# Two-layer transformer trunk with four mixing branches and a gated feed-forward

A Trainium2 kernel in Tile, and a series of changes to it. Each change is traced through the code, then its result is given.

The kernel runs two layers, each with two attention branches, a convolution branch and a retention branch that are merged, projected and followed by a feed-forward in three groups of pairs. Every large product is three F32R matmuls on split high and low parts in `mm3`, accumulated in one of eight PSUM banks that `bank` and `free` hand out. While the kernel is built, `Flow` steps Python generators in an order set by a clock model, so attention, norm chains, weight splits and ada products are issued between the matmuls of the main line. SBUF temporaries share tag `t` with `NT` slots, and weights pass through the tags `raw`, `wh` and `wl`. Dependencies tracked per tile order the engines, and a tile waits for a slot of its tag at its first write.

## The inputs

The reference program's inputs, by name, type and shape:

~~~text
x: float32 [1, 256, 1024]
c: float32 [1, 1024]
ctx: float32 [1, 256, 1024]
c_ctx: float32 [1024]
ada_w: float32 [2, 1024, 6144]
ada_b: float32 [2, 6144]
norm_g: float32 [2, 4, 1024]
w_in: float32 [2, 1024, 8192]
a_dw: float32 [2, 31, 512]
a_dw_b: float32 [2, 512]
a_ln_g: float32 [2, 512]
a_ln_b: float32 [2, 512]
b_sink: float32 [2, 8]
c_decay_logit: float32 [2, 2, 4]
c_gn_g: float32 [2, 512]
d_qn_g: float32 [2, 64]
d_kn_g: float32 [2, 64]
w_br: float32 [2, 4, 512, 1024]
w_o: float32 [2, 1024, 1024]
f_up: float32 [2, 1024, 5632]
f_dw: float32 [2, 3, 5632]
f_dw_b: float32 [2, 5632]
f_down: float32 [2, 2816, 1024]
~~~

## The kernel

This version passes the check below. Parts that the changes do not touch are left out, as marked.

~~~python
from collections import deque
from contextlib import ExitStack
import concourse.bass as bass
import concourse.tile as tile
from concourse import mybir
from concourse._compat import with_exitstack
F32 = mybir.dt.float32
F32R = mybir.dt.float32r
AF = mybir.ActivationFunctionType
ALU = mybir.AluOpType
AX = mybir.AxisListType.X
D = 1024
KD = 8
T = 512
EPS = 1e-6
NPAIR = 22
FD_GROUPS = ((0, 8), (8, 8), (16, 6))
V_NORM, V_ADAB, V_ADW, V_ADB, V_ALG, V_ALB, V_FDW, V_FDB, V_END = 0, 32, 80, 204, 208, 212, 216, 348, 392
R_SINK, R_DEC, R_QN, R_KN, R_END = 0, 8, 16, 80, 144
MERGE_ORDER = (1, 3, 0, 2)
NT = 42
NRAW = 4
SIDE = 8
NW = 4
class Model:
    LAT = 0.25
    OWN = {"PE": 0.0, "DVE": 0.1, "ACT": 0.1, "POOL": 0.1, "DMA": 0.25}
    def __init__(self):
        self.clock = dict.fromkeys(("PE", "DVE", "ACT", "POOL", "DMA"), 0.0)
        self.wrote, self.read, self.before, self.by = {}, {}, {}, {}
    @staticmethod
    def span(ap):
        lo = ap.offset
        return lo, lo + sum((n - 1) * st for st, n in list(ap.ap)[1:])
    def at(self, table, ap):
        e = table.get(ap.name)
        if not e:
            return 0.0
        lo, hi = self.span(ap)
        return max((t for (a, b), t in e.items() if a <= hi and lo <= b), default=0.0)
    def ready(self, ap):
        return self.at(self.wrote, ap) + self.LAT
    def last(self, name):
        return max([0.0, *self.wrote.get(name, {}).values(), *self.read.get(name, {}).values()])
    def account(self, eng, us, outs, ins):
        t = self.clock[eng]
# ... lines 47 to 61 left out
def _size(ap):
    n = 1
    for x in ap.shape[1:]:
        n *= x
    return n
class Engine:
    def __init__(self, model, engine, name):
        self.m, self.e, self.n = model, engine, name
# ... lines 70 to 108 left out
class Flow:
    STREAMS = (("chain", 3.0), ("chain2", 3.0), ("pv", 2.0), ("main", 1.5), ("aux", 1.5), ("fill", 1.0))
    def __init__(self, model):
        self.m = model
        self.post = []
        self.q = {s: deque() for s, _ in self.STREAMS}
        self.wait = {}
        self.weights = None
        self.idle_work = deque()
    def now(self):
        return self.m.clock["PE"]
    def add(self, stream, *gens):
        self.q[stream].extend(gens)
    def after(self, gen):
        self.step(gen)
        if gen in self.wait:
            self.post.append(gen)
    def step(self, gen):
        try:
            self.wait[gen] = next(gen) or ()
            return True
        except StopIteration:
            self.wait.pop(gen, None)
            return False
    def there(self, gen, slack=0.1):
        t = self.now() + slack
        return all((x() if callable(x) else self.m.ready(x) <= t) for x in self.wait.get(gen, ()))
    def behind(self, us):
        t = self.now() + us
        return max(self.m.clock["DVE"], self.m.clock["ACT"]) > t
    def poll(self):
        did = False
        for g in list(self.post):
            if self.there(g):
                did = True
                if not self.step(g):
                    self.post.remove(g)
        if not self.behind(3.0) and self.weights():
            did = True
        for s, lim in self.STREAMS:
            q = self.q[s]
            for _ in range(2):
                if q and self.there(q[0]) and not self.behind(lim):
                    did = True
                    if not self.step(q[0]):
                        q.popleft()
        return did
    def until(self, cond):
        n = 0
        while not cond():
            n += 1
            if n > 20000:
                raise RuntimeError("nothing brings it about")
            if self.poll():
                continue
            if self.idle_work and self.there(self.idle_work[0]):
                if not self.step(self.idle_work[0]):
                    self.idle_work.popleft()
                continue
            self.m.clock["PE"] += 0.1
    def drain(self, *streams):
        self.until(lambda: not any(self.q[s] for s in streams))
    def flush(self):
        self.until(lambda: not self.post)
@with_exitstack
def trunk_kernel(
# ... lines 175 to 182 left out
    dist: bass.AP,
    ada_w: bass.AP,
    w_fm: bass.AP,
    w_tm: bass.AP,
# ... lines 187 to 192 left out
):
    nc = tc.nc
    PSUM = bass.MemoryType.PSUM
# ... lines 196 to 202 left out
    const = ctx.enter_context(tc.tile_pool(name="const", bufs=1))
    wp = ctx.enter_context(tc.tile_pool(name="wp", bufs=2))
    tp = ctx.enter_context(tc.tile_pool(name="tp", bufs=1))
    sp = ctx.enter_context(tc.tile_pool(name="sp", bufs=4))
    psp = ctx.enter_context(tc.tile_pool(name="psp", bufs=1, space=PSUM))
    order = {}
    def turn(t, tag, bufs):
        h = order.setdefault(tag, [])
        if len(h) >= bufs:
            model.before[t.name] = h[-bufs]
        h.append(t.name)
        return t
    def tmp(name, dt=F32):
        return tp.tile([128, 512], dt, tag="t", name=name, bufs=NT)
    def tmps(count, name, width, dt=F32):
        if width == 512:
            return [tmp(name, dt) for _ in range(count)]
        r = []
        for _ in range(count // 2):
            t = tmp(name, dt)
            r += [t[:, 0:256], t[:, 256:512]]
        return r
    def half_tmp(name):
        return turn(tp.tile([128, 256], F32, tag="q", name=name, bufs=4), "q", 4)
    def small(n, name, bufs=4):
        return sp.tile([128, n], F32, tag=f"{name}{n}", name=name, bufs=bufs)
    CAP = {"m": 4, "s": 4, "t": 2, "v": 1}
    used = dict.fromkeys(CAP, 0)
    bank_of, freed = {}, deque()
    def avail(tag, n=1):
        return lambda: used[tag] + n <= CAP[tag] and sum(used.values()) + n <= (8 if tag == "m" else SIDE)
    def bank(tag, name):
        if not avail(tag)():
            flow.until(avail(tag))
        used[tag] += 1
        t = psp.tile([128, 512], F32, tag="p", name=name, bufs=8)
        if len(bank_of) + len(freed) >= 8:
            model.before[t.name] = freed.popleft()
        bank_of[t.name] = tag
        return t
    def free(t):
        used[bank_of.pop(t.name)] -= 1
        freed.append(t.name)
    cT = const.tile([128, KD, 2], F32, name="cT")
    cst_sb = const.tile([128, 640], F32, name="cst_sb")
    vec_sb = const.tile([128, 2, V_END], F32, name="vec_sb")
    row_sb = const.tile([128, 2, R_END], F32, name="row_sb")
# ... lines 250 to 254 left out
    def load_x():
        xs[:] = [[], []]
        for s in range(2):
            for k in range(0, KD, 2):
                t = tmp("xs")
                dma.dma_start(out=t, in_=x_t[:, s, k:k + 2].rearrange("p k t -> p (k t)"))
                xs[s] += [t[:, 0:256], t[:, 256:512]]
    load_x()
    ident = cst_sb[:, 0:128]
    CC = cst_sb[:, 384:512].rearrange("p (t d) -> p t d", t=2)
    SS = cst_sb[:, 512:640].rearrange("p (t d) -> p t d", t=2)
    identr = const.tile([128, 128], F32R, name="identr")
    masks = const.tile([128, 2, 128], F32R, name="masks")
    ones = const.tile([128, 1], F32, name="ones")
    mhalf = const.tile([128, 16], F32, name="mhalf")
    cS = const.tile([128, KD, 32], F32, name="cS")
    cth = const.tile([128, KD, 2], F32, name="cth")
    hh = const.tile([128, KD, T], F32R, name="hh")
    hl = const.tile([128, KD, T], F32R, name="hl")
    ada = const.tile([128, 48, 2], F32, name="ada")
    gain = const.tile([128, 4, KD, 2], F32, name="gain")
    ada_next = const.tile([128, 16, 2], F32, name="ada_next")
    gain_next = const.tile([128, KD, 2], F32, name="gain_next")
    lgs, hdws, hlgs, nsinks, tabs = [], [], [], [], []
    def layer_tables(l):
        row = lambda off, n: row_sb[:, l, off:off + n]
        lg = const.tile([128, 8], F32, name=f"lg{l}")
        lt = const.tile([128, 8], F32, name=f"lt{l}")
        dec = row(R_DEC, 8)
        dve.tensor_scalar(out=lt, in0=dec, scalar1=-1.0, scalar2=None, op0=ALU.mult)
        dve.tensor_tensor(out=lt, in0=lt, in1=dec, op=ALU.min)
        act.activation(out=lt, in_=lt, func=AF.Exp)
        dve.tensor_scalar(out=lt, in0=lt, scalar1=1.0, scalar2=None, op0=ALU.add)
        lgs.append((lg, lt, dec))
        ns = const.tile([128, 8], F32, name=f"nsink{l}")
        dve.tensor_scalar(out=ns, in0=row(R_SINK, 8), scalar1=-1.0, scalar2=None, op0=ALU.mult)
        nsinks.append(ns)
        tb = {}
        for nm, off in (("q", R_QN), ("k", R_KN)):
            ct = const.tile([128, 2, 64], F32, name=f"cc{nm}{l}")
            stb = const.tile([128, 2, 64], F32, name=f"ss{nm}{l}")
# ... lines 296 to 304 left out
        hdw = const.tile([128, 124], F32, name=f"hdw{l}")
        dve.tensor_scalar(out=hdw, in0=vec_sb[:, l, V_ADW:V_ADW + 124], scalar1=0.5, scalar2=None, op0=ALU.mult)
        hdws.append(hdw)
        hlg = const.tile([128, 8], F32, name=f"hlg{l}")
        dve.tensor_scalar(out=hlg, in0=vec_sb[:, l, V_ALG:V_ALG + 8], scalar1=0.5, scalar2=None, op0=ALU.mult)
        hlgs.append(hlg)
    def finish_decays():
        for lg, lt, dec in lgs:
            act.activation(out=lt, in_=lt, func=AF.Ln)
        for lg, lt, dec in lgs:
            dve.scalar_tensor_tensor(out=lg, in0=dec, scalar=0.0, in1=lt, op0=ALU.min, op1=ALU.subtract)
# ... lines 316 to 325 left out
    act.copy(masks, cst_sb[:, 128:384].rearrange("p (t d) -> p t d", t=2))
    def high(src, hi, scale=None):
        if scale is None:
            act.copy(hi, src)
        else:
            act.activation(out=hi, in_=src, func=AF.Copy, scale=scale)
    def low(src, hi, lo, scale=None):
        if scale is None:
            dve.tensor_tensor(out=lo, in0=src, in1=hi.bitcast(F32), op=ALU.subtract)
        else:
            dve.scalar_tensor_tensor(
                out=lo, in0=src, scalar=scale, in1=hi.bitcast(F32), op0=ALU.mult, op1=ALU.subtract
            )
    def mm3(ps, sh, sl, mh, ml, start, stop):
        pe.matmul(ps, sh, mh, start=start, stop=False)
        pe.matmul(ps, sh, ml, start=False, stop=False)
        pe.matmul(ps, sl, mh, start=False, stop=stop)
    def chunks(ps_w, rh, rl, cs, nk, c0=0, pre=None):
        for k in range(nk):
            if pre:
                pre(k)
            for ps, w in ps_w:
                mm3(ps[:, cs], w[0][:, k, c0:c0 + 128], w[1][:, k, c0:c0 + 128], rh(k)[:, cs], rl(k)[:, cs],
                    k == 0, k == nk - 1)
                flow.poll()
    def rsqrt(out_, in_, n):
        pool.tensor_tensor(out=out_, in0=in_, in1=mhalf[:, :n], op=ALU.pow)
    def half(s):
        return slice(256 * s, 256 * s + 256)
    H = lambda k: hh[:, k, :]
    L = lambda k: hl[:, k, :]
    def plan_layer(l):
        full = l == 0
        tmg = lambda g: [(w_tm[l, g, i], 1024) for i in range(4)]
        fm = lambda c: [(w_fm[l, c], 1024)]
        a = []
        for c in range(4):
            a += fm(8 + c) + fm(4 + c)
        c_ = [p for c in range(4) for p in fm(c)] + tmg(3) + tmg(4)
        p = (tmg(1) + tmg(0) + a if full else a + tmg(1) + tmg(0)) + tmg(2)
        for n_, i in enumerate(MERGE_ORDER):
            if n_ == 2:
                p += c_
            for q in range(4):
                p += fm(12 + 8 * i + 2 * q) + [(w_br[l, i, q], 1024)] + fm(12 + 8 * i + 2 * q + 1)
        p += [(w_o[l, c], 1024) for c in range(8)]
        for gi, (p0, nk) in enumerate(FD_GROUPS):
            for k in range(nk):
                p += [(f_up[l, 2 * (p0 + k)], 1024), (f_up[l, 2 * (p0 + k) + 1], 1024)]
                if gi and k == 1:
                    p += [(f_d8[l, gi - 1, c], 1024) for c in range(8)]
        p += [(f_d6[l, c], 768) for c in range(8)]
        return p
# ... lines 379 to 381 left out
    def w_dma():
        j = pos["dma"]
        if j < len(plan):
            pos["dma"] += 1
            src, m = plan[j]
            raws[j] = turn(wp.tile([128, 1024], F32, tag="raw", name="raw", bufs=NRAW), "raw", NRAW)
            dma.dma_start(out=raws[j][:, :m], in_=src.rearrange("p k n -> p (k n)"))
    def split_gen():
        for j, (_, m) in enumerate(plan):
# ... lines 391 to 393 left out
            hi = turn(wp.tile([128, 1024], F32R, tag="wh", name="wh", bufs=NW), "wh", NW)
            lo = turn(wp.tile([128, 1024], F32R, tag="wl", name="wl", bufs=NW), "wl", NW)
# ... lines 396 to 409 left out
    def split_step():
        did = False
        for _ in range(2):
            if splitter in flow.wait and flow.there(splitter, 0.3):
                flow.step(splitter)
                did = True
        return did
    flow.weights = split_step
    def take(k):
        j = pos["take"]
        pos["take"] += 1
        flow.until(lambda: pos["split"] > j)
        m = plan[j][1]
        return [t[:, :m].rearrange("p (k n) -> p k n", k=k) for t in ready.pop(j)]
    def drop():
        pos["live"] -= 1
    def ada_load(l, j):
        r = []
        for k in range(KD):
            t = tmp("adw")
            dma.dma_start(out=t, in_=ada_w[l, j, k])
            r.append(t)
        return r
    def ada_load_idle(l, j):
        t = tp.tile([128, 4, 512], F32, tag="kv", name="adk", bufs=1)
        dma.dma_start(out=t, in_=ada_w[l, j, 0:4].rearrange("k p n -> p k n"))
        r = [t[:, k, :] for k in range(4)]
        for k in range(4, KD):
            z = tp.tile([128, 512], F32, tag="zp", name="adz", bufs=4)
            dma.dma_start(out=z, in_=ada_w[l, j, k])
            r.append(z)
        return r
    ada_done = set()
    def ada_gen(l, j, raw, nxt=False):
        yield (avail("t"), *raw)
        ps = bank("t", "adp")
        for k in range(KD):
            g = k % 4
            pe.matmul(ps[32 * g:32 * g + 32, :], cS[:, k, :], raw[k], start=(k < 4), stop=(k >= 4))
            if k in (2, 5):
                yield
        yield (ps,)
        sb = tmp("adsb")
        act.copy(sb, ps)
        free(ps)
        yield (avail("t"), sb)
        pt = bank("t", "adt")
        for i in range(4):
            pe.transpose(pt[:, i * 128:(i + 1) * 128], sb[:, i * 128:(i + 1) * 128], ident)
        yield (pt,)
        o = (ada_next if nxt else ada)[:, 4 * j:4 * j + 4, :]
        dve.tensor_reduce(
            out=o, in_=pt.rearrange("p (c g r) -> p c r g", c=4, g=4)[:, :, 0:2, :], axis=AX, op=ALU.add
        )
        free(pt)
        b = vec_sb[:, l, V_ADAB + 4 * j:V_ADAB + 4 * j + 4]
        dve.tensor_tensor(out=o, in0=o, in1=b.unsqueeze(2).to_broadcast([128, 4, 2]), op=ALU.add)
        kind, hf = divmod(j, 2)
        idx = {1: 0, 2: 1, 4: 2, 5: 3}.get(kind)
        if idx is not None:
            ks = slice(4 * hf, 4 * hf + 4)
            ng = vec_sb[:, l, V_NORM + 8 * idx + 4 * hf:V_NORM + 8 * idx + 4 * hf + 4]
            dve.scalar_tensor_tensor(
                out=(gain_next[:, ks, :] if nxt else gain[:, idx, ks, :]), in0=o,
                scalar=(1.0 if idx in (0, 2) else 0.0),
                in1=ng.unsqueeze(2).to_broadcast([128, 4, 2]), op0=ALU.add, op1=ALU.mult,
            )
        ada_done.add((l, j))
    def ada_stream(l, js, nxt=False):
        for j in js:
            raw = ada_load(l, j)
            yield from ada_gen(l, j, raw, nxt)
    def ada_need(l, *js):
        return lambda: all((l, j) in ada_done for j in js)
    def norm_row(S):
# ... lines 485 to 498 left out
    def add_sq(S, src, first):
        if first:
            act.activation(out=S, in_=src, func=AF.Square)
        else:
            q = half_tmp("q")
            act.activation(out=q, in_=src, func=AF.Square)
            dve.tensor_tensor(out=S, in0=S, in1=q, op=ALU.add)
    def new_S(name):
        return tp.tile([128, 256], F32, tag="S", name=name, bufs=4)
    hready = set()
    def need(k, segs):
        flow.until(lambda: all((s, k) in hready for s in segs))
    def modulate(which, s, b, ks=range(KD), nxt=False):
        sh0 = (0, 24)[which]
        A, G = (ada_next, gain_next) if nxt else (ada, gain[:, (0, 2)[which]])
        R = b[:, 0:256]
        prev = None
        def rest(k, t):
            dve.scalar_tensor_tensor(
                out=hl[:, k, half(s)], in0=t, scalar=A[:, sh0 + k, s:s + 1], in1=hh[:, k, half(s)].bitcast(F32),
                op0=ALU.add, op1=ALU.subtract,
            )
            hready.add((s, k))
        for k in ks:
            t = half_tmp("ht")
            dve.scalar_tensor_tensor(
                out=t, in0=xs[s][k], scalar=G[:, k, s:s + 1], in1=R, op0=ALU.mult, op1=ALU.mult
            )
            act.activation(out=hh[:, k, half(s)], in_=t, func=AF.Identity, bias=A[:, sh0 + k, s:s + 1])
            if prev:
                rest(*prev)
                yield
            prev = (k, t)
        yield
        rest(*prev)
    def residual(which, s, ys, b, Sx=None, out_dma=False):
        R = b[:, 0:256]
        prev = None
        def add(k, t):
            dve.tensor_tensor(out=xs[s][k], in0=xs[s][k], in1=t, op=ALU.add)
            if Sx is not None:
                add_sq(Sx, xs[s][k], k == 0)
            if out_dma:
                dma.dma_start(out=out[k], in_=xs[s][k])
        for k in range(KD):
            t = half_tmp("rt")
            dve.scalar_tensor_tensor(
                out=t, in0=ys[k][:, half(s)], scalar=gain[:, (1, 3)[which], k, s:s + 1], in1=R,
                op0=ALU.mult, op1=ALU.mult,
            )
# ... lines 549 to 553 left out
    def norm_chain(l, which, s, ys, S):
        nxt = which == 1
        yield (ada_need(l, 4, 5) if which == 0 else ada_need(l, 10, 11),)
        b = yield from norm_row(S)
        Sx = new_S("Sx")
        yield
        yield from residual(which, s, ys, b, Sx)
        free(b)
        b = yield from norm_row(Sx)
        yield (ada_need(l + 1, 0, 1, 2, 3) if nxt else ada_need(l, 6, 7, 8, 9),)
        yield from modulate(0 if nxt else 1, s, b, nxt=nxt)
        free(b)
    def hv(ap, nh):
        return ap.rearrange("p (h d) -> p h d", h=nh)
    def rope(dst, tmp2, src, cc, ss, lead):
        lead = (slice(None),) * lead
        dve.tensor_tensor(out=dst, in0=src, in1=cc, op=ALU.mult)
        for a, b in ((0, 32), (32, 0)):
            ia, ib = lead + (slice(a, a + 32),), lead + (slice(b, b + 32),)
            dve.tensor_tensor(out=tmp2[ia], in0=src[ib], in1=ss[ia], op=ALU.mult)
        dve.tensor_tensor(out=dst, in0=dst, in1=tmp2, op=ALU.add)
    def k_gen(l, br, st):
        off = {"B": 0, "D": 256}[br]
        kv = st["kv"]
        yield (lambda: st["kv_there"] == 4, kv)
        st["KT"] = [tmp("KT", F32R) for _ in range(4)]
        kds = []
        for p in range(2):
            kk = tmp("k0")
            k4 = kk[:, 0:256].rearrange("p (t h d) -> p t h d", t=2, h=2)
            src = kv[:, 2 * p:2 * p + 2, off:off + 128].rearrange("p t (h d) -> p t h d", h=2)
            if br == "D":
                act.activation(out=kk[:, 256:512].rearrange("p (t d) -> p t d", t=2),
                               in_=kv[:, 2 * p:2 * p + 2, off:off + 128], func=AF.Square)
                yield (kk,)
                v, r = small(4, "hv"), small(4, "hr")
                dve.tensor_reduce(out=v, in_=hv(kk[:, 256:512], 4), axis=AX, op=ALU.add)
                dve.tensor_scalar(out=v, in0=v, scalar1=1.0 / 64, scalar2=EPS, op0=ALU.mult, op1=ALU.add)
                rsqrt(r, v, 4)
                yield (r,)
                dst = kk[:, 256:512].rearrange("p (t h d) -> p t h d", t=2, h=2)
                rb = r.rearrange("p (t h) -> p t h", t=2).unsqueeze(3).to_broadcast([128, 2, 2, 64])
                dve.tensor_tensor(out=dst, in0=src, in1=rb, op=ALU.mult)
                src = dst
            if p == 0:
                k2 = tmp("k2")
                cc, ss = st["ktab"]
                b4 = lambda t: t.unsqueeze(2).to_broadcast([128, 2, 2, 64])
                rope(k4, k2[:, 0:256].rearrange("p (t h d) -> p t h d", t=2, h=2), src, b4(cc), b4(ss), 3)
                src = k4
            elif br == "D":
                g = row_sb[:, l, R_KN:R_KN + 64].unsqueeze(1).unsqueeze(1).to_broadcast([128, 2, 2, 64])
                dve.tensor_tensor(out=k4, in0=src, in1=g, op=ALU.mult)
                src = k4
            yield (kk,)
            for t in range(2):
                kd = tmp("kd", F32R).rearrange("p (g a b d) -> p g a b d", g=2, a=2, b=2)
                rb = src[:, t].unsqueeze(2).to_broadcast([128, 2, 2, 64])
                act.copy(kd[:, :, 0], rb)
                yield (kd[:, :, 0],)
                dve.tensor_tensor(out=kd[:, :, 1], in0=rb, in1=kd[:, :, 0].bitcast(F32), op=ALU.subtract)
                kds.append(kd)
                yield
        for tt, kd in enumerate(kds):
            yield (avail("t"), kd)
            pt = bank("t", "ktp")
            for g in range(2):
                for a in range(2):
                    i = (2 * g + a) * 128
                    pe.transpose(
                        pt[:, i:i + 128], kd[:, g, a].rearrange("p b d -> p (b d)").bitcast(F32), ident
                    )
            yield (pt,)
            for i in range(4):
                act.copy(st["KT"][i][:, 128 * tt:128 * tt + 128], pt[:, 128 * i:128 * i + 128])
            free(pt)
        st["keys"] = True
    def q_gen(l, br, st, tts):
        for tt in tts:
            yield (lambda: tt in st["Q"],)
# ... lines 634 to 664 left out
            for i in range(2):
                qq = tmp("qhl", F32R).rearrange("p (h a d) -> p h a d", h=4, a=2)
                high(src[:, 4 * i:4 * i + 4, :], qq[:, :, 0, :])
                qqs.append(qq)
            for i in range(2):
                yield (qqs[i],)
                low(src[:, 4 * i:4 * i + 4, :], qqs[i][:, :, 0, :], qqs[i][:, :, 1, :])
            for i in range(2):
# ... lines 673 to 679 left out
                qt = tmp("QT", F32R)
                act.copy(qt, pt)
                free(pt)
                st["QT"][tt, i] = qt
    def pv_gen(br, st, s, c, P):
        g = c // 2
        nk = 4 if s == 0 else 2
        off = ({"B": 128, "D": 384}[br]) + 64 * g
        pv = None
        PT = {}
        def prod(kc):
            kt = kc + (0 if s == 0 else 2)
            for i in range(2):
                pe.matmul(
                    pv[64 * i:64 * i + 64, 0:256], st["kv"][:, kt, off:off + 64],
                    PT[kc][:, 256 * i:256 * i + 256], start=(kc == 0), stop=(kc == nk - 1),
                )
        for kc in range(nk):
            yield (avail("t"), *(P[q, i] for q in range(2) for i in range(2)))
            pt = bank("t", "ptp")
            for i in range(2):
                for q in range(2):
                    a = (2 * i + q) * 128
                    pe.transpose(pt[:, a:a + 128], P[q, i][:, kc * 128:kc * 128 + 128], ident)
            if kc:
                if pv is None:
                    yield (avail("v"), PT[kc - 1])
                    pv = bank("v", "pv")
                else:
                    yield (PT[kc - 1],)
                prod(kc - 1)
            yield (pt,)
            PT[kc] = tmp("PT")
            act.copy(PT[kc], pt)
            free(pt)
        P.clear()
        yield (PT[nk - 1],)
        prod(nk - 1)
        yield (pv,)
        yh, yl = st["yh"][c][:, half(s)], st["yl"][c][:, half(s)]
        high(pv[:, 0:256], yh)
        yield (yh,)
        low(pv[:, 0:256], yh, yl)
        free(pv)
    def attn_gen(br, st, segs):
        st["yh"] = tmps(4, "yh", 256 * len(segs), F32R)
        st["yl"] = tmps(4, "yl", 256 * len(segs), F32R)
        for s in segs:
# ... lines 728 to 730 left out
            for c in range(4):
                g = c // 2
                yield (lambda: len(flow.q["pv"]) < 2,)
                P = {}
# ... lines 735 to 796 left out
    def layer(l, segs):
# ... lines 798 to 801 left out
        qts = list(range(2 * n))
        lg, hdw, hlg = lgs[l][0], hdws[l], hlgs[l]
        def vcol(off, i=0):
            return vec_sb[:, l, off + i:off + i + 1]
        def seg3(t):
            return t[:, cols].rearrange("p (s t) -> p s t", s=n)
        def pair_tmp(lst, m, name, dt=F32):
            if lst[m] is None:
                lst[m - m % 2:m - m % 2 + 2] = tmps(2, name, Tq, dt)
            return lst[m]
        def tm_group(tts, evac, pre=None):
            ps = {}
            for k2 in range(4):
                wh, wl = take(2)
                for k in (2 * k2, 2 * k2 + 1):
                    if pre:
                        pre(k)
                    for tt in tts:
                        if k == 0:
                            ps[tt] = bank("m", "tm")
                        s = slice(128 * tt, 128 * tt + 128)
                        mm3(ps[tt], hh[:, k, s], hl[:, k, s], wh[:, k % 2, :], wl[:, k % 2, :], k == 0, k == KD - 1)
                        if k == KD - 1:
                            flow.after(evac(tt, ps[tt]))
                        flow.poll()
                drop()
        def to_sbuf(dst):
            def f(tt, ps):
                yield (ps,)
                t = tmp("tmo")
                act.copy(t, ps)
                free(ps)
                dst[tt] = t
            return f
        stB = {"QT": {}, "Q": {}, "ktab": (CC, SS), "qtab": (CC, SS), "nsink": nsinks[l], "kv_there": 0}
        stD = {"QT": {}, "Q": {}, "ktab": tabs[l]["k"], "qtab": tabs[l]["q"], "kv_there": 0}
        stA, stC = {}, {}
        def evac_kv(tt, ps):
            yield (ps,)
            if tt == 0:
                stB["kv"] = stD["kv"] = tp.tile([128, 4, 512], F32, tag="kv", name="kv", bufs=1)
            act.copy(stB["kv"][:, tt, :], ps)
            free(ps)
            stB["kv_there"] += 1
            stD["kv_there"] += 1
        zp, co = {}, {}
        def gate_a(c, pg, pa, box):
            yield (pg,)
            th = tmp("ath")
            act.activation(out=th[:, cols], in_=pg[:, cols], func=AF.Tanh, scale=0.5)
            free(pg)
            yield (lambda: box,)
            yield (th, pa)
            z = tp.tile([128, 2, 286], F32, tag="zp", name="zp", bufs=4)
            dve.memset(z[:, :n, 0:15], 0.0)
            dve.memset(z[:, :n, 271:286], 0.0)
            dve.scalar_tensor_tensor(
                out=z[:, :n, 15:271], in0=seg3(th), scalar=1.0, in1=seg3(pa), op0=ALU.add, op1=ALU.mult
            )
            free(pa)
            zp[c] = z
        def proj_a(pre=None):
            for c in range(4):
                pg, pa = bank("m", "pg"), bank("m", "pa")
                box = []
                w = take(8)
                if pre and c == 0:
                    w2 = take(8)
                    chunks([(pg, w), (pa, w2)], H, L, cols, KD, pre=pre)
                    drop()
                    drop()
                    flow.after(gate_a(c, pg, pa, box))
                else:
                    chunks([(pg, w)], H, L, cols, KD)
                    drop()
                    flow.after(gate_a(c, pg, pa, box))
                    w = take(8)
                    chunks([(pa, w)], H, L, cols, KD)
                    drop()
                box.append(1)
        def conv_gen(c0):
            cs = (c0, c0 + 1)
            yield (lambda: all(c in zp for c in cs),)
            yield tuple(zp[c] for c in cs)
            for c in cs:
                co[c] = tmp("co")
                act.activation(
                    out=seg3(co[c]), in_=zp[c][:, :n, 0:256], func=AF.Identity, scale=hdw[:, c:c + 1],
                    bias=vcol(V_ADB, c),
                )
            yield tuple(co[c] for c in cs)
            for j in range(1, 31):
                for c in cs:
                    dve.scalar_tensor_tensor(
                        out=seg3(co[c]), in0=zp[c][:, :n, j:j + 256], scalar=hdw[:, 4 * j + c:4 * j + c + 1],
                        in1=seg3(co[c]), op0=ALU.mult, op1=ALU.add,
                    )
                yield
            for c in cs:
                del zp[c]
        def conv_norm_gen():
            nt = len(qts)
            mv = sp.tile([128, 4, 2], F32, tag="amv", name="amv", bufs=1)
            for tt in qts:
                yield (avail("t"), *(co[c] for c in range(4)))
                pt = bank("t", "atp")
                for c in range(4):
                    pe.transpose(pt[:, c * 128:(c + 1) * 128], co[c][:, tt * 128:(tt + 1) * 128], ident)
                yield (pt,)
                bs = sp.tile([128, 6], F32, tag="abs", name="abs", bufs=2)
# ... lines 912 to 914 left out
            ve = sp.tile([128, 4], F32, tag="ave", name="ave", bufs=1)
            dve.tensor_scalar(out=ve[:, :nt], in0=mv[:, :nt, 1], scalar1=EPS, scalar2=None, op0=ALU.add)
            rr = sp.tile([128, 4, 2], F32, tag="arr", name="arr", bufs=1)
# ... lines 918 to 955 left out
        CQ, CK, CV, CG = {}, {}, {}, {}
        cst_c = {}
        def proj_c():
# ... lines 959 to 964 left out
                def ev(dst, a, p, cw):
                    yield (p,)
                    t = tmp("CQK")
                    act.copy(t[:, cw], p[:, cw])
                    free(p)
                    dst[a] = t
# ... lines 971 to 975 left out
            for i in range(4):
                dma.dma_start(out=cst_c["d"][i], in_=dist[:, i])
            def evac_cg(tt, ps):
                yield (ps,)
                th = tmp("cth")
                act.activation(out=th, in_=ps, func=AF.Tanh, scale=0.5)
                yield (th,)
                g = tmp("CG")
                dve.scalar_tensor_tensor(out=g, in0=th, scalar=1.0, in1=ps, op0=ALU.add, op1=ALU.mult)
                free(ps)
                dve.tensor_tensor(out=g, in0=g, in1=gn_sb, op=ALU.mult)
                CG[tt] = g
            tm_group(qts, evac_cg)
        def ret_gen():
# ... lines 990 to 992 left out
            for h in range(4):
# ... lines 994 to 999 left out
                dve.scalar_tensor_tensor(out=e1, in0=dt_[1], scalar=lb, in1=e1, op0=ALU.mult, op1=ALU.add)
                act.activation(out=e2, in_=dt_[2], func=AF.Exp, scale=lf)
                act.activation(out=e3, in_=dt_[3], func=AF.Exp, scale=lb)
                yield (e1, e3)
                act.activation(out=e1, in_=e1, func=AF.Exp)
                dve.tensor_tensor(out=e2, in0=e2, in1=e3, op=ALU.add)
                yield (e1,)
# ... lines 1007 to 1010 left out
                q, k = CQ[h // 2], CK[h // 2]
                scD = {}
                for s in segs:
                    for kind, js in ((("ll", (0, 1)), ("cl", (2, 3))) if s == 0 else (("cc", (2, 3)),)):
                        yield (avail("s"), q, k)
                        b = bank("s", "csc")
                        for i, j in enumerate(js):
                            pe.matmul(
                                b[:, 256 * i:256 * i + 256], k[r, 128 * j:128 * j + 128], q[r, half(s)],
                                start=True, stop=True,
                            )
                        yield (b,)
                        t = tmp("scD")
# ... lines 1024 to 1028 left out
                yield (avail("v"),)
                o = bank("v", "co")
                hs = slice(128 * h, 128 * h + 128)
                for tt in qts:
# ... lines 1033 to 1035 left out
                    yield tuple(scD[kind] for kind, _, _ in src)
                    for i, (kind, jc, kt) in enumerate(src):
                        a = 256 * jc + 128 * qq
                        pe.matmul(
# ... lines 1040 to 1044 left out
                bs = sp.tile([128, 4, 6], F32, tag="cbs", name="cbs", bufs=2)
                mv = sp.tile([128, 4, 2], F32, tag="cmv", name="cmv", bufs=2)
# ... lines 1047 to 1075 left out
        def combine(m, pg, pb, box, first, last):
# ... lines 1077 to 1089 left out
            if last:
# ... lines 1091 to 1094 left out
                low(acc[m][:, cols], ah[:, cols], al[:, cols], scale=0.5)
        def merge(st, first=False, last=False, there=None):
            wb = None
            for m in range(KD):
# ... lines 1099 to 1112 left out
        def project(which, rh, rl, nk, ys, first, last):
            tail = 3 if last and full else 0
            end = last and l == 1 and which == 1
            Ss = {s: new_S("Sy") for s in segs} if last else {}
            got = {s: 0 for s in segs}
            def ev(m, p, cs, ss):
                yield (p,)
                pair_tmp(ys, m, "ys")
                if first:
                    act.copy(ys[m][:, cs], p[:, cs])
                else:
                    dve.tensor_tensor(out=ys[m][:, cs], in0=ys[m][:, cs], in1=p[:, cs], op=ALU.add)
                free(p)
                if last:
                    for s in ss:
                        yield (ys[m][:, half(s)],)
                        add_sq(Ss[s], ys[m][:, half(s)], m == 0)
                        got[s] += 1
            def chain(s):
                yield (lambda: got[s] == KD,)
                if end:
                    b = yield from norm_row(Ss[s])
                    yield
                    yield from residual(1, s, ys, b, out_dma=True)
                    free(b)
                else:
                    yield from norm_chain(l, which, s, ys, Ss[s])
            if last:
                hready.clear()
                for s in segs:
                    flow.add(("chain", "chain2")[s], chain(s))
            held = []
            for m in range(KD):
                p = bank("m", "op")
                w = take(nk)
                cs, ss = (cols, segs) if m < KD - tail else (half(0), segs[:1])
                chunks([(p, w)], rh, rl, cs, nk)
                flow.after(ev(m, p, cs, ss))
                if m >= KD - tail:
                    held.append((m, w))
                else:
                    drop()
            for m, w in held:
                p = bank("m", "op")
                chunks([(p, w)], rh, rl, half(1), nk)
                drop()
                flow.after(ev(m, p, half(1), segs[1:]))
        gh, gl = [None] * NPAIR, [None] * NPAIR
        def fw(j, c):
            i = V_FDW + 44 * j + c
            return vec_sb[:, l, i:i + 1]
        def conv_center(v, p, c):
            act.activation(out=v[:, cols], in_=p[:, cols], func=AF.Identity, scale=fw(1, c), bias=vcol(V_FDB, c))
        def conv_sides(v, p, c):
            for j, a, b in ((0, 1, 0), (2, 0, 1)):
                dve.scalar_tensor_tensor(
                    out=seg3(v)[:, :, a:a + 255], in0=seg3(p)[:, :, b:b + 255], scalar=fw(j, c),
                    in1=seg3(v)[:, :, a:a + 255], op0=ALU.mult, op1=ALU.add,
                )
        def ffn_act(p, pa, pb, box):
            yield (pa,)
            va = tmp("va")
# ... lines 1175 to 1214 left out
        def down(gi, ys):
            p0, nk = FD_GROUPS[gi]
            rh = lambda k: gh[p0 + k]
            def rl(k):
                return gl[p0 + k]
            flow.until(lambda: all(p in up_done for p in range(p0, p0 + nk - 1)))
            flow.until(lambda: p0 + nk - 1 in up_done)
            project(1, rh, rl, nk, ys, gi == 0, gi == 2)
            for k in range(nk):
                gh[p0 + k] = gl[p0 + k] = None
        qg = lambda br, st: [q_gen(l, br, st, (2 * s, 2 * s + 1)) for s in segs]
        def go(stream, *gens):
            for g in gens:
                flow.add(stream, g)
# ... lines 1229 to 1242 left out
        tm_group(qts, to_sbuf(stD["Q"]))
        flow.drain("aux", "main", "pv")
        go("aux", *qg("D", stD))
        go("main", attn_gen("D", stD, segs))
        merge(stB, first=True)
        flow.drain("aux", "main", "pv")
        if full:
            go("fill", conv_gen(0), conv_gen(2))
        go("fill", conv_norm_gen())
        merge(stD)
        proj_c()
        go("main", ret_gen())
        merge(stA, there=lambda: not flow.q["fill"])
        flow.drain("main")
        go("aux", ada_stream(l, range(4, 10) if l == 0 else (6, 7, 8)))
        merge(stC, last=True)
        flow.drain("aux")
        if l == 0:
            load_x()
        js = (10, 11) if l == 0 else (9, 10, 11)
        for i, j in enumerate(js):
            flow.idle_work.append(ada_gen(l, j, (ada_load if i else ada_load_idle)(l, j)))
        flow.flush()
        ys = [None] * KD
        project(0, lambda k: acch[k], lambda k: accl[k], KD, ys, True, True)
        if full:
            banks = [bank("m", "f0") for _ in range(4)]
            ws = [take(8) for _ in range(4)]
            chunks(list(zip(banks, ws)), H, L, half(0), KD, pre=lambda k: need(k, (0,)))
            for p in range(2):
                up_pair(p, banks[2 * p:2 * p + 2], ws[2 * p:2 * p + 2], half(1), pre=lambda k: need(k, (1,)))
        else:
            up_pair(0, pre=lambda k: need(k, (0,)))
            up_pair(1)
        flow.until(lambda: not flow.idle_work)
        if l == 0:
            go("aux", ada_stream(1, (0, 2, 1, 3), nxt=True))
        ys = [None] * KD
        for gi, (p0, nk) in enumerate(FD_GROUPS):
            for p in range(p0, p0 + nk):
                if p > 1:
                    up_pair(p)
                if gi and p == p0 + 1:
                    down(gi - 1, ys)
        flow.drain("aux")
        if l == 0:
            for i, j in enumerate((4, 5)):
                flow.idle_work.append(ada_gen(1, j, (ada_load if i else ada_load_idle)(1, j)))
        down(2, ys)
        if l == 0:
            flow.until(lambda: not flow.idle_work)
        else:
            flow.drain("chain")
    raw0 = {j: ada_load(0, j) for j in (0, 2)}
    for _ in range(2):
        w_dma()
    raw0.update({j: ada_load(0, j) for j in (1, 3)})
    for _ in range(NRAW - 2):
        w_dma()
    S0 = [new_S("Sx") for _ in range(2)]
# ... lines 1303 to 1305 left out
    def start_chain(s):
        b = yield from norm_row(S0[s])
        yield (ada_need(0, 0, 2),)
        yield from modulate(0, s, b, range(0, 4))
        yield (ada_need(0, 1, 3),)
        yield from modulate(0, s, b, range(4, 8))
        free(b)
# ... lines 1313 to 1318 left out
_ARGS = ["x_t", "c_t", "vec", "rows", "gn", "cst", "dist", "ada_w", "w_fm", "w_tm", "w_br", "w_o", "f_up", "f_d8",
         "f_d6"]
def _layout(inp):
# ... lines 1322 to 1324 left out
    A = {}
    def feat(v):
        return v.reshape(v.shape[:-1] + (-1, 128))
# ... lines 1328 to 1368 left out
    def units(w, n):
        k, c = w.shape[-2:]
        w = w.reshape(w.shape[:-2] + (k // 128, 128, c // n, n))
        return np.moveaxis(w, (-2, -3), (-4, -3))
# ... lines 1373 to 1389 left out
def kernel(**inputs):
# ... lines 1391 to 1398 left out
    for name in _ARGS:
        a = arrs[name]
        arrays[f"in_{name}"] = a
        args.append(nc.dram_tensor(f"in_{name}", a.shape, _mybir.dt.from_np(a.dtype), kind="ExternalInput").ap())
    args.append(nc.dram_tensor("out_x", (8, 128, 256), F32, kind="ExternalOutput").ap())
# ... lines 1404 to 1409 left out
~~~

## The check

Each version is built for the chip and then run in the instruction-level simulator with its race detector on. The run must end, and the outputs must be finite and agree with the reference within bounds. A version can fail by a data race (a PSUM bank conflict among them), a semaphore race, a deadlock, NaN or inf, wrong values, a read of memory that it has not written, or a refusal by the build. The simulator fills memory that was never written with NaN and refuses most reads of bytes that still belong to an earlier tile. Tile gives a tile its slot at its first write; tiles of one tag take their slots in the order in which the code first writes them, while other ready work may be reordered; a deadlock over slots is found when the kernel is built.

## Change 1, to the kernel above

~~~diff
--- before.py
+++ after.py
@@ -18,7 +18,7 @@
 V_NORM, V_ADAB, V_ADW, V_ADB, V_ALG, V_ALB, V_FDW, V_FDB, V_END = 0, 32, 80, 204, 208, 212, 216, 348, 392
 R_SINK, R_DEC, R_QN, R_KN, R_END = 0, 8, 16, 80, 144
 MERGE_ORDER = (1, 3, 0, 2)
-NT = 42
+NT = 58
 NRAW = 4
 SIDE = 8
 NW = 4
@@ -161,9 +161,10 @@
                 raise RuntimeError("nothing brings it about")
             if self.poll():
                 continue
-            if self.idle_work and self.there(self.idle_work[0]):
-                if not self.step(self.idle_work[0]):
-                    self.idle_work.popleft()
+            g = next((g for g in self.idle_work if self.there(g)), None)
+            if g:
+                if not self.step(g):
+                    self.idle_work.remove(g)
                 continue
             self.m.clock["PE"] += 0.1
     def drain(self, *streams):
@@ -269,8 +270,7 @@
     mhalf = const.tile([128, 16], F32, name="mhalf")
     cS = const.tile([128, KD, 32], F32, name="cS")
     cth = const.tile([128, KD, 2], F32, name="cth")
-    hh = const.tile([128, KD, T], F32R, name="hh")
-    hl = const.tile([128, KD, T], F32R, name="hl")
+    hh, hl = [None] * KD, [None] * KD
     ada = const.tile([128, 48, 2], F32, name="ada")
     gain = const.tile([128, 4, KD, 2], F32, name="gain")
     ada_next = const.tile([128, 16, 2], F32, name="ada_next")
@@ -352,8 +352,8 @@
         pool.tensor_tensor(out=out_, in0=in_, in1=mhalf[:, :n], op=ALU.pow)
     def half(s):
         return slice(256 * s, 256 * s + 256)
-    H = lambda k: hh[:, k, :]
-    L = lambda k: hl[:, k, :]
+    H = lambda k: hh[k]
+    L = lambda k: hl[k]
     def plan_layer(l):
         full = l == 0
         tmg = lambda g: [(w_tm[l, g, i], 1024) for i in range(4)]
@@ -429,15 +429,6 @@
             t = tmp("adw")
             dma.dma_start(out=t, in_=ada_w[l, j, k])
             r.append(t)
-        return r
-    def ada_load_idle(l, j):
-        t = tp.tile([128, 4, 512], F32, tag="kv", name="adk", bufs=1)
-        dma.dma_start(out=t, in_=ada_w[l, j, 0:4].rearrange("k p n -> p k n"))
-        r = [t[:, k, :] for k in range(4)]
-        for k in range(4, KD):
-            z = tp.tile([128, 512], F32, tag="zp", name="adz", bufs=4)
-            dma.dma_start(out=z, in_=ada_w[l, j, k])
-            r.append(z)
         return r
     ada_done = set()
     def ada_gen(l, j, raw, nxt=False):
@@ -515,16 +506,18 @@
         prev = None
         def rest(k, t):
             dve.scalar_tensor_tensor(
-                out=hl[:, k, half(s)], in0=t, scalar=A[:, sh0 + k, s:s + 1], in1=hh[:, k, half(s)].bitcast(F32),
+                out=hl[k][:, half(s)], in0=t, scalar=A[:, sh0 + k, s:s + 1], in1=hh[k][:, half(s)].bitcast(F32),
                 op0=ALU.add, op1=ALU.subtract,
             )
             hready.add((s, k))
         for k in ks:
+            if hh[k] is None:
+                hh[k], hl[k] = tmp("hh", F32R), tmp("hl", F32R)
             t = half_tmp("ht")
             dve.scalar_tensor_tensor(
                 out=t, in0=xs[s][k], scalar=G[:, k, s:s + 1], in1=R, op0=ALU.mult, op1=ALU.mult
             )
-            act.activation(out=hh[:, k, half(s)], in_=t, func=AF.Identity, bias=A[:, sh0 + k, s:s + 1])
+            act.activation(out=hh[k][:, half(s)], in_=t, func=AF.Identity, bias=A[:, sh0 + k, s:s + 1])
             if prev:
                 rest(*prev)
                 yield
@@ -820,7 +813,7 @@
                         if k == 0:
                             ps[tt] = bank("m", "tm")
                         s = slice(128 * tt, 128 * tt + 128)
-                        mm3(ps[tt], hh[:, k, s], hl[:, k, s], wh[:, k % 2, :], wl[:, k % 2, :], k == 0, k == KD - 1)
+                        mm3(ps[tt], hh[k][:, s], hl[k][:, s], wh[:, k % 2, :], wl[:, k % 2, :], k == 0, k == KD - 1)
                         if k == KD - 1:
                             flow.after(evac(tt, ps[tt]))
                         flow.poll()
@@ -1139,6 +1132,7 @@
                     yield from norm_chain(l, which, s, ys, Ss[s])
             if last:
                 hready.clear()
+                hh[:], hl[:] = [None] * KD, [None] * KD
                 for s in segs:
                     flow.add(("chain", "chain2")[s], chain(s))
             held = []
@@ -1261,7 +1255,7 @@
             load_x()
         js = (10, 11) if l == 0 else (9, 10, 11)
         for i, j in enumerate(js):
-            flow.idle_work.append(ada_gen(l, j, (ada_load if i else ada_load_idle)(l, j)))
+            flow.idle_work.append(ada_gen(l, j, ada_load(l, j)))
         flow.flush()
         ys = [None] * KD
         project(0, lambda k: acch[k], lambda k: accl[k], KD, ys, True, True)
@@ -1286,8 +1280,8 @@
                     down(gi - 1, ys)
         flow.drain("aux")
         if l == 0:
-            for i, j in enumerate((4, 5)):
-                flow.idle_work.append(ada_gen(1, j, (ada_load if i else ada_load_idle)(1, j)))
+            for j in (4, 5):
+                flow.idle_work.append(ada_gen(1, j, ada_load(1, j)))
         down(2, ys)
         if l == 0:
             flow.until(lambda: not flow.idle_work)
~~~

The change makes `hh` and `hl` lists of per-chunk tag `t` tiles with `NT` at 58, puts every ada load in that tag, and lets `until` step any ready generator in `idle_work`. Two things are to be checked: whether 58 slots serve all tag `t` tiles in write order, and whether all readers of the old `hh` and `hl` are issued before `project` resets the lists.

`hh` and `hl` take 16 tiles of 2 KiB per partition, the 32 KiB that left `const`, and `NT` grows by 16. The other new load is the ada tiles. At `project(0, ...)` of layer 0 there are 8 `xs`, 16 `acch` and `accl`, 16 ada and 8 `ys` tiles: 48. The new `hh` and `hl` are written in `modulate`, after `got[s] == KD`, when every `ys` tile has its slot. What still reads `acch` and `accl` then is the `held` products, which go into existing `ys` tiles, so those 16 slots come free without a new tag `t` tile. At `down(2, ys)` the six pairs of `gh` and `gl` stand in place of `acch` and `accl`, and in layer 1 even full-width tiles beside 24 ada tiles make 24 + 8 + 16 + 8 = 56. Generators of `idle_work` stepped out of turn cannot block each other, since `ada_gen` calls `free(ps)` before it asks for the `adt` bank. No circle forms in 58 slots.

`project` resets the lists only with `last`. `project(0, ...)` follows `proj_c` and all four merges, and `down(2, ys)` follows the loop that calls `up_pair` through p = 21. `chunks` and `tm_group` look up the tile as they issue each matmul, so earlier matmuls keep the old tile. `rest` looks up `hh[k]` before `hready.add((s, k))`, the entry `need` waits for. Both segments meet in one tile through `if hh[k] is None`.

Verdict: it passes the check.

Result: the version passed the check.

## Change 2, on top of change 1

~~~diff
--- before.py
+++ after.py
@@ -18,7 +18,7 @@
 V_NORM, V_ADAB, V_ADW, V_ADB, V_ALG, V_ALB, V_FDW, V_FDB, V_END = 0, 32, 80, 204, 208, 212, 216, 348, 392
 R_SINK, R_DEC, R_QN, R_KN, R_END = 0, 8, 16, 80, 144
 MERGE_ORDER = (1, 3, 0, 2)
-NT = 58
+NT = 42
 NRAW = 4
 SIDE = 8
 NW = 4
@@ -1254,7 +1254,7 @@
         if l == 0:
             load_x()
         js = (10, 11) if l == 0 else (9, 10, 11)
-        for i, j in enumerate(js):
+        for j in js:
             flow.idle_work.append(ada_gen(l, j, ada_load(l, j)))
         flow.flush()
         ys = [None] * KD
~~~

The change lowers `NT` from 58 to 42 while `hh`, `hl` and all ada loads stay in tag `t`, and drops an unused loop index. Two things are to be checked: whether the ada tiles queued in `idle_work` are released without waiting on a later tag `t` tile, and whether 42 slots cover the tag `t` tiles that must be live together.

`ada_load` writes 8 tag `t` tiles for each of layer 0's two queued generators, 16 in all. `xs` holds 8 and `acch` with `accl` 16, so 40 of 42 slots are taken and 2 remain for eight `ys`, while `until` reads the ada tiles only when `poll` finds nothing. This place is short, but the attention branches come earlier in the layer and run short first.

There `attn_gen("D", stD, segs)` runs beside `merge(stB, first=True)`. `hh` and `hl` hold 16 slots, since `proj_c` still reads them. Branch B's `yh` and `yl` hold 8 until the last m of the merge, `KT` holds 4 and one chunk's `P` 4. Of the 10 left, `QT` wants up to 8 and `acc` grows to 8, beside the gate and `Q` tiles.

With all 42 taken, `act.copy(PT[kc], pt)` waits. `P`, `QT` and `KT` are freed by attention steps behind that copy. The merge's next `acc` is first written behind `PT`, so its banks stay uncopied, its products stop, and `yh`, `yl`, `hh` and `hl` stay held. The circle is closed.

Verdict: it deadlocks.

Result: the version deadlocked.

~~~text
DeadlockException: Deadlock detected!
Tile PT_2402 (needed by I-2403, InstTensorCopy from kernel.py::96) is waiting for a slot of tag 't' of pool 'tp' (bufs=42); all of that tag's slots are held by KT_1143, KT_1144, KT_1145, KT_1146, P_2306, P_2307, P_2351, P_2352, QT_2150, QT_2249, QT_2261, QT_2371, QT_2394, acc_2121, acc_2122, acc_2298, hh_348, hh_353, hh_359, hh_368, hh_489, hh_494, hh_500, hh_509, hl_349, hl_354, hl_360, hl_369, hl_490, hl_495, hl_501, hl_510, mth_2363, tmo_2033, yh_820, yh_821, yh_822, yh_823, yl_824, yl_825, yl_826, yl_827.
Tile raw_2485 (needed by I-2486, InstDMACopy from kernel.py::96) is waiting for a slot of tag 'raw' (without tag= or offset=, a tile's tag is its name) of pool 'wp' (bufs=4); all of that tag's slots are held by raw_2182, raw_2213, raw_2267, raw_2400.
[cut]
~~~

## Change 3, on top of change 1

~~~diff
--- before.py
+++ after.py
@@ -1132,7 +1132,6 @@
                     yield from norm_chain(l, which, s, ys, Ss[s])
             if last:
                 hready.clear()
-                hh[:], hl[:] = [None] * KD, [None] * KD
                 for s in segs:
                     flow.add(("chain", "chain2")[s], chain(s))
             held = []
@@ -1254,7 +1253,7 @@
         if l == 0:
             load_x()
         js = (10, 11) if l == 0 else (9, 10, 11)
-        for i, j in enumerate(js):
+        for j in js:
             flow.idle_work.append(ada_gen(l, j, ada_load(l, j)))
         flow.flush()
         ys = [None] * KD
~~~

The change removes the reset of `hh` and `hl` in `project`, so `modulate` rewrites the first set of tiles throughout the kernel, and drops an unused loop index. Two things are to be checked: whether each rewrite of `hh` and `hl` follows all reads of the previous contents, and whether the other tag `t` tiles obtain slots while those sixteen stay held.

After `start_chain`, `modulate` runs from the chains that `project` adds, and these start after `got[s] == KD`. `project(0, ...)` follows all merges and `down(2, ys)` follows every `up_pair`, so the matmuls reading the previous contents are issued before the rewrite, and the tracked write-after-read dependency orders them. This place holds.

With `hh[k]` never `None` again, the same 16 tiles stay in use and keep 16 slots. At `project(0, ...)` of layer 0, `load_x()` holds 8, `acch` and `accl` 16, and two `ada_load` calls 16: 56 of 58. Two `ys` tiles fit, and the copy into the third waits.

`hh`, `hl` and `xs` are next used by the chains, which need all eight `ys`. `acch` and `accl` are read to the end of 8 + 3 = 11 products; with two copied out and eight banks, only ten can be written. `until` steps `idle_work` only when its condition fails and `poll` has nothing to do, and the waits that leave it idle are mainly those of `need` for the chains, after the products. Ada reads issued there need an `adp` bank of tag `p`, which is first written behind the banks of all eleven products. No holder can let go: the third `ys` waits forever.

Verdict: it deadlocks.

Result: the version deadlocked.

~~~text
DeadlockException: Deadlock detected!
Tile raw_5809 (needed by I-5810, InstDMACopy from kernel.py::96) is waiting for a slot of tag 'raw' (without tag= or offset=, a tile's tag is its name) of pool 'wp' (bufs=4); all of that tag's slots are held by raw_5611, raw_5672, raw_5727, raw_5767.
[cut]
~~~

## Change 4, on top of change 1

~~~diff
--- before.py
+++ after.py
@@ -161,10 +161,9 @@
                 raise RuntimeError("nothing brings it about")
             if self.poll():
                 continue
-            g = next((g for g in self.idle_work if self.there(g)), None)
-            if g:
-                if not self.step(g):
-                    self.idle_work.remove(g)
+            if self.idle_work and self.there(self.idle_work[0]):
+                if not self.step(self.idle_work[0]):
+                    self.idle_work.popleft()
                 continue
             self.m.clock["PE"] += 0.1
     def drain(self, *streams):
@@ -1254,7 +1253,7 @@
         if l == 0:
             load_x()
         js = (10, 11) if l == 0 else (9, 10, 11)
-        for i, j in enumerate(js):
+        for j in js:
             flow.idle_work.append(ada_gen(l, j, ada_load(l, j)))
         flow.flush()
         ys = [None] * KD
~~~

The change makes `until` step only the head of `idle_work`, removing it with `popleft` when finished, and drops an unused loop index. Two things are to be checked: whether the head of `idle_work` always becomes ready without a generator behind it, and whether the queued ada tiles release their tag `t` slots before later tag `t` tiles depend on them.

`ada_gen` yields on `avail("t")`, on its own `raw` tiles and on its own `ps`, `sb` and `pt`. Its eight loads are issued by `ada_load` before the generator enters `idle_work`. A generator that has not been stepped holds no bank, and the head calls `free(ps)` before it asks for the `adt` bank, so one of the two `t` banks is enough. The consumers follow queue order: layer 0 needs 10 and 11 together, and in layer 1 the first norm chain needs 9, which is the head of `(9, 10, 11)`. The head never waits for a generator behind it.

At `project(0, ...)` of layer 0 the holders are 8 `xs`, 16 `acch` and `accl`, and 16 ada tiles; with 8 `ys` this makes 48 of 58, even with no ada tile released. The next 16, the new `hh` and `hl`, are written after all `ys`, when only the `held` products still read `acch` and `accl`. Those products need no new tag `t` tile, so 8 + 8 + 16 + 16 = 48 follows. At `down(2, ys)` the six pairs of `gh` and `gl` stand in place of `acch` and `accl`, and in layer 1 the tiles of three generators make at most 24 + 8 + 16 + 8 = 56. Stepping the generators one by one leaves these tiles their slots.

Verdict: it passes the check.

Result: the version passed the check.

## Change 5, on top of change 4

~~~diff
--- before.py
+++ after.py
@@ -18,7 +18,7 @@
 V_NORM, V_ADAB, V_ADW, V_ADB, V_ALG, V_ALB, V_FDW, V_FDB, V_END = 0, 32, 80, 204, 208, 212, 216, 348, 392
 R_SINK, R_DEC, R_QN, R_KN, R_END = 0, 8, 16, 80, 144
 MERGE_ORDER = (1, 3, 0, 2)
-NT = 58
+NT = 42
 NRAW = 4
 SIDE = 8
 NW = 4
@@ -565,18 +565,19 @@
             dve.tensor_tensor(out=tmp2[ia], in0=src[ib], in1=ss[ia], op=ALU.mult)
         dve.tensor_tensor(out=dst, in0=dst, in1=tmp2, op=ALU.add)
     def k_gen(l, br, st):
-        off = {"B": 0, "D": 256}[br]
+        yield (lambda: st["kv_there"] == 4,)
         kv = st["kv"]
-        yield (lambda: st["kv_there"] == 4, kv)
+        yield kv
         st["KT"] = [tmp("KT", F32R) for _ in range(4)]
         kds = []
         for p in range(2):
             kk = tmp("k0")
             k4 = kk[:, 0:256].rearrange("p (t h d) -> p t h d", t=2, h=2)
-            src = kv[:, 2 * p:2 * p + 2, off:off + 128].rearrange("p t (h d) -> p t h d", h=2)
+            kp = kv[p].rearrange("p (t c) -> p t c", t=2)[:, :, 0:128]
+            src = kp.rearrange("p t (h d) -> p t h d", h=2)
             if br == "D":
                 act.activation(out=kk[:, 256:512].rearrange("p (t d) -> p t d", t=2),
-                               in_=kv[:, 2 * p:2 * p + 2, off:off + 128], func=AF.Square)
+                               in_=kp, func=AF.Square)
                 yield (kk,)
                 v, r = small(4, "hv"), small(4, "hr")
                 dve.tensor_reduce(out=v, in_=hv(kk[:, 256:512], 4), axis=AX, op=ALU.add)
@@ -676,14 +677,15 @@
     def pv_gen(br, st, s, c, P):
         g = c // 2
         nk = 4 if s == 0 else 2
-        off = ({"B": 128, "D": 384}[br]) + 64 * g
+        off = 128 + 64 * g
         pv = None
         PT = {}
         def prod(kc):
             kt = kc + (0 if s == 0 else 2)
             for i in range(2):
                 pe.matmul(
-                    pv[64 * i:64 * i + 64, 0:256], st["kv"][:, kt, off:off + 64],
+                    pv[64 * i:64 * i + 64, 0:256],
+                    st["kv"][kt // 2][:, 256 * (kt % 2) + off:256 * (kt % 2) + off + 64],
                     PT[kc][:, 256 * i:256 * i + 256], start=(kc == 0), stop=(kc == nk - 1),
                 )
         for kc in range(nk):
@@ -830,12 +832,14 @@
         stA, stC = {}, {}
         def evac_kv(tt, ps):
             yield (ps,)
-            if tt == 0:
-                stB["kv"] = stD["kv"] = tp.tile([128, 4, 512], F32, tag="kv", name="kv", bufs=1)
-            act.copy(stB["kv"][:, tt, :], ps)
+            for i, st in enumerate((stB, stD)):
+                kv = st.setdefault("kv", [])
+                if tt % 2 == 0:
+                    kv.append(tmp("kv"))
+                c = 256 * (tt % 2)
+                act.copy(kv[tt // 2][:, c:c + 256], ps[:, 256 * i:256 * i + 256])
+                st["kv_there"] += 1
             free(ps)
-            stB["kv_there"] += 1
-            stD["kv_there"] += 1
         zp, co = {}, {}
         def gate_a(c, pg, pa, box):
             yield (pg,)
@@ -844,11 +848,9 @@
             free(pg)
             yield (lambda: box,)
             yield (th, pa)
-            z = tp.tile([128, 2, 286], F32, tag="zp", name="zp", bufs=4)
-            dve.memset(z[:, :n, 0:15], 0.0)
-            dve.memset(z[:, :n, 271:286], 0.0)
+            z = tmp("zp")
             dve.scalar_tensor_tensor(
-                out=z[:, :n, 15:271], in0=seg3(th), scalar=1.0, in1=seg3(pa), op0=ALU.add, op1=ALU.mult
+                out=z[:, cols], in0=th[:, cols], scalar=1.0, in1=pa[:, cols], op0=ALU.add, op1=ALU.mult
             )
             free(pa)
             zp[c] = z
@@ -878,15 +880,19 @@
             for c in cs:
                 co[c] = tmp("co")
                 act.activation(
-                    out=seg3(co[c]), in_=zp[c][:, :n, 0:256], func=AF.Identity, scale=hdw[:, c:c + 1],
+                    out=co[c][:, cols], in_=zp[c][:, cols], func=AF.Identity, scale=hdw[:, 60 + c:61 + c],
                     bias=vcol(V_ADB, c),
                 )
             yield tuple(co[c] for c in cs)
-            for j in range(1, 31):
+            for j in range(31):
+                if j == 15:
+                    continue
+                a, b = max(15 - j, 0), max(j - 15, 0)
                 for c in cs:
                     dve.scalar_tensor_tensor(
-                        out=seg3(co[c]), in0=zp[c][:, :n, j:j + 256], scalar=hdw[:, 4 * j + c:4 * j + c + 1],
-                        in1=seg3(co[c]), op0=ALU.mult, op1=ALU.add,
+                        out=seg3(co[c])[:, :, a:256 - b], in0=seg3(zp[c])[:, :, b:256 - a],
+                        scalar=hdw[:, 4 * j + c:4 * j + c + 1], in1=seg3(co[c])[:, :, a:256 - b],
+                        op0=ALU.mult, op1=ALU.add,
                     )
                 yield
             for c in cs:
~~~

The change lowers `NT` to 42, moves `kv` and `zp` into tag `t` tiles, splits `kv` by branch and token pair, and replaces the padded convolution with clipped taps around a centre tap. Two things are to be checked: whether 42 slots cover all tag `t` tiles live together, including `hh`, `hl` and ada loads, and whether `conv_gen`'s clipped slices pair each tap with the right columns.

`plan_layer` puts the convolution projections `a` behind the kv and Q groups in layer 0, so `gate_a` runs beside branch B's attention. `hh` and `hl` hold 16 slots for later projections. The two branches' `kv` take 4, `KT` 4, one chunk's `P` 4, `QT` up to 8, `yh` and `yl` grow to 8 and `zp` to 4: 48 against 42.

Once 42 are held, `act.copy(PT[kc], pt)` waits. `P`, `QT`, `KT` and B's `kv` are freed by attention steps behind it, B's `yh` and `yl` by the merge, and D's `kv` by D's attention, which is queued after B's. An `ath` tile is freed by writing `z = tmp("zp")`, which follows `PT` in the tag's order. `zp` waits for `conv_gen`, queued after `merge(stB, first=True)`, which needs this attention, and `hh` and `hl` are read there too. The circle is closed. A later shortage, 8 `xs`, 16 `acch` and `accl` and 16 ada tiles before eight `ys`, is not reached.

In `conv_gen`, output t reads input t + j - 15 for both signs of j - 15, and the centre scale `hdw[:, 60 + c:61 + c]` is tap 15. The clipped taps hold.

Verdict: it deadlocks.

Result: the version deadlocked.

~~~text
DeadlockException: Deadlock detected!
Tile raw_1347 (needed by I-1348, InstDMACopy from kernel.py::96) is waiting for a slot of tag 'raw' (without tag= or offset=, a tile's tag is its name) of pool 'wp' (bufs=4); all of that tag's slots are held by raw_1092, raw_1217, raw_902, raw_966.
Tile PT_1289 (needed by I-1290, InstTensorCopy from kernel.py::96) is waiting for a slot of tag 't' of pool 'tp' (bufs=42); all of that tag's slots are held by KT_633, KT_634, KT_635, KT_636, P_1133, P_1134, P_1231, P_1232, QT_1010, QT_1032, QT_1107, QT_1138, QT_904, QT_960, ath_1284, hh_348, hh_353, hh_359, hh_368, hh_489, hh_494, hh_500, hh_509, hl_349, hl_354, hl_360, hl_369, hl_490, hl_495, hl_501, hl_510, k0_1279, kd_1246, kd_1261, kv_602, kv_604, kv_614, kv_616, yh_827, yl_831, zp_1189, zp_956.
[cut]
~~~
